# A change to a kernel

A Trainium2 kernel in raw Bass. Each change is traced through the code before it is run; then its result is given, and at the end why.

## The inputs

From the reference program:

~~~python
D_MODEL = 2048
BATCH = 1
SEQ = 512
DEPTH = 1
DEC_BATCH = 8
DEC_SEQ = 4
PAST_LEN = 4096
PAGE_SIZE = 128
N_META = 16
NORM_EPS = 1e-6
A_WIDTH = D_MODEL
A_HEAD = 64
A_HEADS = A_WIDTH // A_HEAD
DECAY_LORA = max(32, int(round(1.8 * D_MODEL ** 0.5 / 32)) * 32)
AAA_LORA = max(32, int(round(1.8 * D_MODEL ** 0.5 / 32)) * 32)
LNX_EPS = 64e-5
B_HEADS = 4
B_KDIM = D_MODEL // 2
B_VDIM = D_MODEL
B_HK = B_KDIM // B_HEADS
B_HV = B_VDIM // B_HEADS
GATE_LORA = 16
GATE_TAU = 16.0
CHUNK = 64
SHIFT_COLS = 3 * A_WIDTH + DECAY_LORA + AAA_LORA
SHIFT_SPLITS = (A_WIDTH, 2 * A_WIDTH, 3 * A_WIDTH, 3 * A_WIDTH + DECAY_LORA)
REST_SIZES = (A_WIDTH, B_KDIM, B_KDIM, B_VDIM, GATE_LORA, B_VDIM, D_MODEL, D_MODEL)
REST_SPLITS = tuple(int(i) for i in np.cumsum(REST_SIZES)[:-1])
N_COLS = SHIFT_COLS + sum(REST_SIZES)
kernel_name = "hybrid_rwkv7_gla_gated_decoder_step"
_drawn_inputs = setup_inputs
def setup_inputs(seed: int = 0) -> dict:
    key = jax.random.key(seed)
    ks = jax.random.split(key, 24)
    nrm = lambda k, s, sc: jax.random.normal(k, s, jnp.float32) * sc
    D = D_MODEL
    return {
        "x_prompt": nrm(ks[0], (BATCH, SEQ, D), 1.0),
        "x_sample": nrm(ks[1], (DEC_BATCH, DEC_SEQ, D), 1.0),
        "state_rwkv": nrm(ks[2], (DEPTH, DEC_BATCH, A_HEADS, A_HEAD, A_HEAD), 0.5),
        "state_shift": nrm(ks[3], (DEPTH, DEC_BATCH, SHIFT_COLS), 1.0),
        "state_gla": nrm(ks[4], (DEPTH, DEC_BATCH, B_HEADS, B_HK, B_HV), 1.0),
        "meta_tokens": nrm(ks[5], (N_META, D), 1.0),
        "norm_pre": 1.0 + nrm(ks[6], (DEPTH, D), 0.05),
        "w_in": nrm(ks[7], (DEPTH, D, N_COLS), D ** -0.5),
        "rwkv_mu": jax.random.uniform(ks[8], (DEPTH, SHIFT_COLS), jnp.float32, 0.0, 1.0),
        "rwkv_w0": jax.random.uniform(ks[9], (DEPTH, A_WIDTH), jnp.float32, -6.0, 0.0),
        "rwkv_w2": nrm(ks[10], (DEPTH, DECAY_LORA, A_WIDTH), DECAY_LORA ** -0.5),
        "rwkv_a0": nrm(ks[11], (DEPTH, A_WIDTH), 0.1),
        "rwkv_a2": nrm(ks[12], (DEPTH, AAA_LORA, A_WIDTH), AAA_LORA ** -0.5),
        "rwkv_k_k": 0.85 + nrm(ks[13], (DEPTH, A_WIDTH), 0.05),
        "rwkv_k_a": 1.0 + nrm(ks[14], (DEPTH, A_WIDTH), 0.05),
        "rwkv_r_k": nrm(ks[15], (DEPTH, A_HEADS, A_HEAD), 0.1),
        "rwkv_lnx_w": 1.0 + nrm(ks[16], (DEPTH, A_WIDTH), 0.05),
        "rwkv_lnx_b": nrm(ks[17], (DEPTH, A_WIDTH), 0.01),
        "gla_gk_w2": nrm(ks[18], (DEPTH, GATE_LORA, B_KDIM), GATE_LORA ** -0.5),
        "gla_gk_b": nrm(ks[19], (DEPTH, B_KDIM), 0.1),
        "gla_norm_w": 1.0 + nrm(ks[20], (DEPTH, B_HV), 0.05),
        "w_out": nrm(ks[21], (DEPTH, D, D), D ** -0.5),
        "norm_post": 1.0 + nrm(ks[22], (DEPTH, D), 0.05),
    }
def setup_inputs(seed=0):
    import zlib
    import numpy as np
    out = dict(_drawn_inputs(seed))
    spreads = {}
    factors = {'rwkv_lnx_b': 8.0}
    for name, (base, spread) in spreads.items():
        noise = np.random.default_rng([zlib.crc32(name.encode()), seed]).standard_normal(out[name].shape)
        drawn = base * np.exp(spread * noise) if base else spread * noise
        out[name] = __import__('jax').numpy.asarray(drawn.astype(out[name].dtype))
    for name, factor in factors.items():
        out[name] = (out[name] * factor).astype(out[name].dtype)
    return out
~~~

## The kernel

This version passes the check below. Parts that the changes do not touch are left out, as marked.

~~~python
from contextlib import ExitStack
from itertools import chain
import numpy as np
import concourse.bass as bass
from concourse import mybir
F32 = mybir.dt.float32
F32R = mybir.dt.float32r
I32 = mybir.dt.int32
ACT = mybir.ActivationFunctionType
ALU = mybir.AluOpType
MUL, ADD, SUB, MIN, MAX = ALU.mult, ALU.add, ALU.subtract, ALU.min, ALU.max
ds = bass.ds
P = 128
D = 2048
KT = D // P
META, SEQ, NSEQ, TS = 16, 512, 8, 4
TP = META + SEQ
T = TP + NSEQ * TS
TOK = T - META
HALF = T // 2
C = 64
# ... lines 22 to 27 stand in the diff
GN = GF + 1
HEAD, LORA, GLORA = 64, 96, 16
SHIFT = 3 * D + 2 * LORA
NPAIR = D // P
BH, BK_, BV = 4, 256, 512
# ... lines 33 to 40 left out
ZW = 1 + TP + NSEQ * (TS + 1)
DV, DS, DG = 55, 11, 5
DED = 2
DCV, DCS, DCG = 66, 24, 3
# ... lines 45 to 47 left out
        self.sem, self.name, self.per = ctx.enter_context(nc.semaphore(name)), name, per
        self.count = self.bias = 0
    def next(self, i):
        self.count += 1
        return self.at(i, self.count)
    def at(self, i, k):
        assert k + self.bias > 0, self.name
        return i * self.per + (k + self.bias)
# ... lines 56 to 59 left out
def build(nc, x_prompt, x_sample, state_rwkv, state_shift, state_gla, meta_tokens, norm_pre, w_in, rwkv_mu, rwkv_w0,
# ... lines 61 to 63 left out
    with ctx:
        def sb(name, shape, dt=F32):
            return ctx.enter_context(nc.sbuf_tensor(name, shape, dt))
        def sig(name, per=0):
            return Signal(ctx, nc, name, per)
        psum = ctx.enter_context(nc.psum_tensor("psum", [P, 8, 512], F32))
        bank = [psum[:, n, :] for n in range(8)]
# ... lines 71 to 75 left out
        ident = sb("ident", [P, P])
# ... lines 77 to 110 left out
        class Projection:
# ... lines 112 to 138 left out
            def steps(self, pe, i, t, width=P, first=0, tokens=HALF):
                for half in range(2):
                    cols = slice(first + half * tokens, first + (half + 1) * tokens)
                    for k in range(KT):
# ... lines 143 to 149 left out
                        mm = pe.matmul(out, lo, act_hi[:, k, cols], start=False, stop=(k == KT - 1))
# ... lines 151 to 158 left out
        ar = Arena()
# ... lines 160 to 166 left out
        a_pool, a_ones, a_eps = sig("a_pool"), sig("a_ident"), sig("a_eps")
        v_order, s_order = sig("a_vector"), sig("a_scalar")
        waited = sig("waited")
        rows_of = [P, P, P, P, LAST]
        with nc.Block() as block:
            @block.sync
            def _(sp):
# ... lines 174 to 185 left out
                for t, cols in enumerate(((3 * D, COL_GLO), (3 * D + LORA,))):
                    for half in range(2):
                        sp.wait_ge(pb.lo.sem, pb.lo.at(0, 2 * t - 1 + half))
                        for n, col in enumerate(cols):
                            width, rows = (GLORA if n else LORA), slice(half * D // 2, (half + 1) * D // 2)
# ... lines 191 to 193 left out
            def _(pool):
# ... lines 195 to 197 left out
                pool.affine_select(out=ident[:, :], in_=ident[:, :], compare_op=ALU.not_equal, fill=1.0, base=0,
                                   pattern=[[-1, P]], channel_multiplier=1).then_inc(a_ones.sem, 1)
# ... lines 200 to 311 left out
            def _(pe):
                pe.wait_ge(a_ones.sem, 1)
                for t in range(5):
                    n = rows_of[t]
                    pe.wait_ge(a_xs.sem, t + 1)
                    for g in range(4):
                        if t:
                            pe.wait_ge(a_lo.sem, 4 * (t - 1) + g + 1)
                        for k in range(4):
                            mm = pe.transpose(bank[g][:, k * P:k * P + n], x_in[t][0:n, (4 * g + k) * P:(4 * g + k + 1) * P],
# ... lines 322 to 332 left out
        def to_shift_buffer(eng, i, mine, proj, t, z, n=P, halves=(0, 1)):
# ... lines 334 to 341 left out
            nc.scalar.copy(z[0:n, 1 + HALF:1 + TP], bank[1][0:n, 0:TP - HALF]).then_inc(mine.sem, 1)
            eng.wait_ge(mine.sem, mine.next(i))
            nc.scalar.copy(shift_buffers(z)[0:n, :, 1:], bank[1][0:n, TP - HALF:HALF].rearrange("p (s t) -> p s t", s=NSEQ)).then_inc(proj.evacuated.sem, 1)
            eng.wait_ge(proj.evacuated.sem, proj.evacuated.next(i))
        def token_shift(eng, i, mine, z, out, mu, n=P, done=None, scratch=None):
# ... lines 347 to 349 left out
            eng.tensor_tensor(seqs(scratch)[0:n], z5[0:n, :, 0:TS], z5[0:n, :, 1:], SUB).then_inc(mine.sem, 1)
            eng.wait_ge(mine.sem, mine.next(i))
            eng.scalar_tensor_tensor(out=out[0:n, 0:TP], in0=scratch[0:n, 0:TP], scalar=mu, in1=z[0:n, 1:1 + TP],
                                          op0=MUL, op1=ADD).then_inc(mine.sem, 1)
            eng.wait_ge(mine.sem, mine.next(i))
            signal = done or mine
            eng.scalar_tensor_tensor(out=seqs(out)[0:n], in0=seqs(scratch)[0:n], scalar=mu, in1=z5[0:n, :, 1:],
                                          op0=MUL, op1=ADD).then_inc(signal.sem, 1)
            eng.wait_ge(signal.sem, signal.next(i))
# ... lines 359 to 365 stand in the diff
            def _(pool):
                mine, i = g_order, 0
# ... lines 368 to 373 left out
                for t in range(2):
# ... lines 375 to 377 left out
                    pool.tensor_copy(shift_out[0:LORA, 48 + t, 1:9], shift_buffers(zb_[t])[0:LORA, :, TS]).then_inc(saved.sem, 1)
                    pool.wait_ge(saved.sem, saved.next(i))
            @block.scalar
            def _(act):
                mine, i = s_order, 0
                pb.split_hi(act, 0, mine, 1, widths[1], landed=48)
                for half in range(2):
                    act.wait_ge(pb.half.sem, pb.half.at(i, half + 1))
                    nc.scalar.copy(gate_low[:, half * HALF:(half + 1) * HALF], bank[half][LORA:LORA + GLORA, 0:HALF]).then_inc(mine.sem, 1)
# ... lines 387 to 405 left out
        ar = Arena()
# ... lines 407 to 411 left out
        v_rows = ar(GN, BV)
        qk = [ar(T) for _ in range(2)]
        exp_ = [ar(T) for _ in range(2)]
        q_s = exp_
        att = ar(GN, GC)
# ... lines 417 to 438 stand in the diff
        lora_first = ar.at - BK_
# ... lines 440 to 445 stand in the diff
            return own_signals[-1]
        scope = ctx.enter_context(ExitStack())
# ... lines 448 to 452 left out
        def load_rwkv(sp, i, t):
            col = TILES[t % 6] + t // 6 * P
            pd.load(sp, i, t, lambda h: w_in[0, h * D // 2:(h + 1) * D // 2, ds(i * P + col, P)])
        v_order, s_order, g_order = own("c_vector", DCV), own("c_scalar", DCS), own("c_pool", DCG)
        v_first, s_first = own("c_vector_first"), own("c_scalar_first")
        o_all = arena[:, o_first:o_first + 4 * T].rearrange("p (n t) -> p n t", n=4)
        gk_done, gk_x, gk_abs, gk_ln = own("c_gk_done", 2), own("c_gk_x", 2), own("c_gk_abs", 2), own("c_gk_ln", 2)
        level_diff, level_exp, level_ready = own("c_level_diff", 14), own("c_level_exp", 14), own("c_level_ready", 7)
        level_done, level_taken = own("c_level_done", 8), own("c_level_taken", 8)
        b_exp, kd_diff, kd_exp, kd_ready, kd_turned, kd_rows_ready = (own("c_" + n, 2) for n in (
            "b_exp", "kd_diff", "kd_exp", "kd_ready", "kd_turned", "kd_rows"))
# ... lines 464 to 470 stand in the diff
        rows8_done, v_8_ready, kd_8_ready, o_rows_done, o_rows_ready = (own("c_" + n, 1) for n in (
            "rows8_done", "v_8", "kd_8", "o_rows_done", "o_rows"))
# ... lines 473 to 480 stand in the diff
            n = T if level <= TS else TP if level <= TAIL else NF * C
            return x[:, 0:n].rearrange("p (n h u) -> p n h u", h=2, u=level // 2)
        def span_ends(x):
            return ((x[:, 0:GF * GC].rearrange("p (c t) -> p c t", c=GF), slice(0, GF)),
                    (x[:, GF * GC:TP].unsqueeze(1), slice(GF, GN)), (seqs(x), slice(GN, GN + NSEQ)))
# ... lines 486 to 489 left out
        with nc.Block() as block:
            @block.sync
            def _(sp):
                sp.sem_inc(pc.lo.sem, 2)
                def load(i, t):
                    n = t % 12
                    first, step, n = ((COL_K, BK_, n), (COL_Q, BK_, n - 2), (COL_V, BV, n - 4), (COL_ZB, BV, n - 8))[
# ... lines 497 to 510 left out
            def _(pool):
                def load_gate(at):
                    pool.dma_start(gk_w[LORA:LORA + GLORA, :], gla_gk_w2[0, :, at]).then_inc(load_gk.sem, 16)
                load_gate(slice(0, BK_))
                def load_lora(at):
                    for n, w in enumerate((rwkv_w2, rwkv_a2)):
                        pool.dma_start(lora_w[n][0:LORA, :], w[0, :, at]).then_inc(load_low.sem, 16)
                load_lora(slice(0, P))
# ... lines 519 to 530 stand in the diff
                            pool.affine_select(out=m, in_=m, compare_op=ALU.is_ge, fill=0.0, base=base,
                                               pattern=[[-sign * level, GC // level], [0, level // 2]], channel_multiplier=sign).then_inc(mine.sem, 1)
                            pool.wait_ge(mine.sem, mine.next(i))
                pool.memset(member_c, 1.0).then_inc(mine.sem, 1)
                pool.wait_ge(mine.sem, mine.next(i))
                pool.memset(pick, 0.0).then_inc(mine.sem, 1)
                pool.wait_ge(mine.sem, mine.next(i))
                pool.memset(place, 0.0).then_inc(mine.sem, 1)
# ... lines 539 to 549 stand in the diff
                    pool.wait_ge(mine.sem, mine.next(i))
                    pool.affine_select(out=place[rows], in_=place[rows], compare_op=ALU.not_equal, fill=1.0, base=0,
                                       pattern=[[-1, NSEQ * TS]], channel_multiplier=1).then_inc(mine.sem, 1)
# ... lines 553 to 555 left out
                pool.memset(v_rows[:, GF, :], 0.0).then_inc(mine.sem, 1)
# ... lines 557 to 559 left out
                pool.memset(span_start[:, 0:GF * GC].rearrange("p (c t) -> p c t", c=GF)[:, :, C:C + 1], 1.0).then_inc(mine.sem, 1)
# ... lines 561 to 565 left out
                for n in range(2):
                    pool.memset(q_tail[n], 0.0).then_inc(mine.sem, 1)
                    pool.wait_ge(mine.sem, mine.next(i))
                pool.sem_inc(stored.sem, 1)
                def head_of(i, last=False):
# ... lines 571 to 578 stand in the diff
                        pool.wait_ge(gk_done.sem, gk_done.at(i, 2))
                        pool.sem_inc(waited.sem, 1)
                        load_gate(ds(i * BK_ + BK_, BK_))
                    for n in range(2):
                        pool.wait_ge(q_s_ready.sem, q_s_ready.at(i, n + 1))
                        pool.sem_inc(waited.sem, 1)
                        pool.tensor_copy(q_tail[n][:, 0:TAIL], q_s[n][:, MAIN:TP]).then_inc(mine.sem, 1)
                        pool.wait_ge(mine.sem, mine.next(i))
                        pool.sem_inc(waited.sem, 1)
                        signal = tails_ready if n else mine
# ... lines 589 to 614 stand in the diff
                    pool.sem_inc(stored.sem, 1)
                    mine.close()
# ... lines 617 to 620 left out
            def _(act):
                act.sem_inc(pc.half.sem, 3)
                act.sem_inc(tail_root.sem, 1)
                activation, copy = nc.scalar.activation, nc.scalar.copy
# ... lines 625 to 667 left out
                def head_of(i, last=False):
# ... lines 669 to 759 left out
                    gate_of(3, 1)
                    if last:
# ... lines 762 to 768 stand in the diff
                            act.wait_ge(sq_added.sem, sq_added.at(i, n - 1))
                        activation(qk[min(n, 1)][:, 0:MAIN], o_g[n][:, 0:MAIN], ACT.Square).then_inc(squared.sem, 1)
# ... lines 771 to 773 left out
                    activation(exp_[0][:, 0:MAIN], bank[3], ACT.Sqrt, scale=16.0 / BV, bias=tiny[:, 3:4]).then_inc(root.sem, 1)
                    act.wait_ge(root.sem, root.next(i))
# ... lines 776 to 787 stand in the diff
                    activation(sq_tail[:, 0:4 * LAST].rearrange("p (n t) -> p n t", n=4), o_all[:, :, MAIN:T], ACT.Square).then_inc(tail_squared.sem, 1)
                    act.wait_ge(tail_squared.sem, tail_squared.next(i))
# ... lines 790 to 799 left out
                    activation(rs_tail, bank[3][:, 0:LAST], ACT.Sqrt, scale=16.0 / BV, bias=tiny[:, 3:4]).then_inc(tail_root.sem, 1)
# ... lines 801 to 808 left out
            def _(dve):
                tt, stt = dve.tensor_tensor, dve.scalar_tensor_tensor
# ... lines 811 to 815 left out
                def gate_scan(i, mine, head, n):
                    dve.wait_ge(gk_ln.sem, gk_ln.at(i, 2 * head + n + 1))
                    stt(out=exp_[n], in0=b_g[n], scalar=0.0, in1=qk[n], op0=MIN, op1=SUB).then_inc(mine.sem, 1)
                    dve.wait_ge(mine.sem, mine.next(i))
                    dve.tensor_tensor_scan(b_g[n], span_start, exp_[n], 0.0, MUL, ADD).then_inc(mine.sem, 1)
# ... lines 821 to 832 left out
                def head_of(i, last=False):
                    restart()
# ... lines 835 to 841 stand in the diff
                        dve.copy_predicated(att[:, 0:GF, :], bc(m, GF).bitcast(I32), bank[2].rearrange("p (c t) -> p c t", c=GF)).then_inc(signal.sem, 1)
                        dve.wait_ge(signal.sem, signal.next(i))
                        if w:
                            dve.sem_inc(waited.sem, 1)
                            dve.copy_predicated(att[0:w, GF, 0:w], m[0:w, 0:w].bitcast(I32), bank[3][0:w, 0:w]).then_inc(level_taken.sem, 1)
                            dve.wait_ge(level_taken.sem, level_taken.next(i))
                    def diff(level):
                        L = LEVELS[level]
                        for n in range(2):
                            b = blocks(b_g[n], L).rearrange("p n h u -> p n (h u)")
                            mid = b[:, :, L // 2 - 1:L // 2]
                            tt(blocks(exp_[n], L).rearrange("p n h u -> p n (h u)"), b, mid.to_broadcast(list(b.shape)), SUB).then_inc(level_diff.sem, 1)
                            dve.wait_ge(level_diff.sem, level_diff.next(i))
                    def factors(level):
                        L = LEVELS[level]
                        for n in range(2):
                            dve.wait_ge(level_exp.sem, level_exp.at(i, 2 * level + n - 1))
                            for h, x in enumerate((k_g[n], q_g[n])):
                                signal = level_ready if n and h else mine
                                tt(blocks(qk[n], L)[:, :, h, :], blocks(exp_[n], L)[:, :, h, :], blocks(x, L)[:, :, h, :], MUL).then_inc(signal.sem, 1)
                                dve.wait_ge(signal.sem, signal.next(i))
                    def rows(n):
# ... lines 864 to 870 left out
                    def gate(n, half):
                        dve.wait_ge(gate_tanh.sem, gate_tanh.at(i, 2 * n + half + 1))
                        pc.evacuated.count = 2 * (8 + n) + half
                        if half:
                            stt(out=gz_tail[:, n, :], in0=gz[n][:, MAIN:T], scalar=1.0, in1=bank[1][:, MAIN - HALF:HALF], op0=ADD, op1=MUL).then_inc(mine.sem, 1)
                            dve.wait_ge(mine.sem, mine.next(i))
                        cols = slice(HALF, MAIN) if half else slice(0, HALF)
                        stt(out=gz[n][:, cols], in0=gz[n][:, cols], scalar=1.0, in1=bank[half][:, 0:cols.stop - cols.start], op0=ADD, op1=MUL).then_inc(pc.evacuated.sem, 1)
                        dve.wait_ge(pc.evacuated.sem, pc.evacuated.next(i))
                    def state(c):
# ... lines 881 to 884 left out
                        for n in range(2):
                            signal = s_ready if n else mine
                            if c:
                                stt(out=gstate[c % 2][:, n, :], in0=gstate[(c - 1) % 2][:, n, :], scalar=ends[:, n, c:c + 1],
                                    in1=bank[b + n], op0=MUL, op1=ADD).then_inc(signal.sem, 1)
# ... lines 890 to 909 stand in the diff
                        stt(out=o, in0=o, scalar=params[:, NORM_W + n:NORM_W + n + 1], in1=exp_[0][:, 0:MAIN], op0=MUL, op1=MUL).then_inc(mine.sem, 1)
                        dve.wait_ge(mine.sem, mine.next(i))
                        tt(o, o, gz[n][:, 0:MAIN], MUL).then_inc(signal.sem, 1)
                        dve.wait_ge(signal.sem, signal.next(i))
                    def more(t):
                        if not last:
                            pc.split_lo(dve, i, mine, t)
                        elif t < 15:
# ... lines 918 to 962 left out
                    for n in range(2):
                        dve.wait_ge(kd_exp.sem, kd_exp.at(i, n + 1))
                        tt(qk[n], qk[n], k_g[n], MUL).then_inc(kd_ready.sem, 1)
# ... lines 966 to 977 left out
                    gate(3, 0)
                    state(3)
# ... lines 980 to 989 stand in the diff
                        tt(qk[0][:, 0:MAIN], qk[0][:, 0:MAIN], qk[1][:, 0:MAIN], ADD).then_inc(sq_added.sem, 1)
                        dve.wait_ge(sq_added.sem, sq_added.next(i))
                    seq_state(0)
                    seq_state(1)
                    dve.wait_ge(root.sem, root.at(i, 1))
# ... lines 995 to 1011 stand in the diff
                        for n in range(2):
                            gate_abs(i, 1, n)
# ... lines 1014 to 1020 left out
                    tt(gz_tail, gz_tail, params[:, NORM_W:NORM_W + 4].unsqueeze(2).to_broadcast([P, 4, LAST]), MUL).then_inc(mine.sem, 1)
# ... lines 1022 to 1030 left out
            def _(pe):
                pe.sem_inc(pc.evacuated.sem, 2)
                mm, tr = pe.matmul, pe.transpose
                def gate_logits(i, head, n):
# ... lines 1035 to 1043 stand in the diff
                    m.then_inc(gk_done.sem, 1)
                fill = pc.steps(pe, 0, 0)
                for _ in range(16):
                    next(fill)
                gate_logits(0, 0, 0)
                gate_logits(0, 0, 1)
                for _ in fill:
# ... lines 1051 to 1063 left out
                def head_of(i, last=False):
                    fill = chain(*(pc.steps(pe, i, t) for t in range(4, 12 if last else 16)), rwkv_tiles() if last else ())
                    def run(n):
                        for _ in range(n):
                            next(fill, None)
# ... lines 1069 to 1124 left out
                    kv = lambda n: slice(n * P, (n + 1) * P)
                    for c in range(GN):
# ... lines 1127 to 1133 left out
                        if c:
                            pe.wait_ge(s_ready.sem, s_ready.at(i, c))
                            pe.sem_inc(waited.sem, 1)
                        if c == GF:
                            break
                        if c >= 2:
                            pe.wait_ge(o_read.sem, o_read.at(i, c - 1))
                            pe.sem_inc(waited.sem, 1)
                        for n in range(4):
                            out = bank[2 + c % 2][:, n * GC:(n + 1) * GC]
                            if c:
                                for k in range(2):
                                    mm(out, gstate[(c - 1) % 2][:, k, kv(n)], q_s[k][:, c * GC:(c + 1) * GC], start=(k == 0), stop=False)
                            m = mm(out, v_rows[:, c, kv(n)], att[:, c, :], start=(c == 0), stop=True)
                        m.then_inc(o_done.sem, 1)
                        run(18)
# ... lines 1150 to 1158 stand in the diff
                    pe.sem_inc(waited.sem, 1)
                    pe.wait_ge(tails_ready.sem, tails_ready.at(i, 1))
                    pe.sem_inc(waited.sem, 1)
# ... lines 1162 to 1196 stand in the diff
                        mm(o8[n][:, TAIL:LAST], o_rows8[:, kv(n)], place, start=False, stop=False, skip_group_check=True)
                    for n in range(4):
                        m = mm(o8[n], v_rows[:, GF, kv(n)], att[:, GF, 0:LAST], start=False, stop=True, skip_group_check=True)
                    m.then_inc(o_done.sem, 1)
                    if not last:
                        gate_logits(i, 1, 0)
                        run(6)
                        gate_logits(i, 1, 1)
# ... lines 1205 to 1210 stand in the diff
                    for _ in fill:
                        pass
# ... lines 1213 to 1233 left out
        ar = Arena()
        ar.at = 2 * ZW
# ... lines 1236 to 1239 left out
        ar.at = early
# ... lines 1241 to 1243 left out
        ar.at = early
# ... lines 1245 to 1247 left out
        ar.at = middle
# ... lines 1249 to 1268 left out
        v_order, s_order, g_order = sig("d_vector", DV), sig("d_scalar", DS), sig("d_pool", DG)
# ... lines 1270 to 1285 left out
        y_state, y_ready, s_done, s_ready = sig("d_y_state", 1), sig("d_y_ready", 1), sig("d_s_done", NF), sig("d_s_ready", NF)
        uv8_ready = sig("d_uv8", 2)
        s8_done, s8_next = sig("d_s8_done", 1), sig("d_s8_next", 1)
        mean_done, centred, squared, var_done, root = sig("d_mean_done", 1), sig("d_centred", 1), sig("d_squared", 1), sig("d_var_done", 1), sig("d_root", 1)
        merged = sig("d_merged", 1)
        out_turned, out_read = sig("d_out_turned", 3), sig("d_out_read", 3)
        load_s8, load_ob = sig("d_load_s8", 16 * NSEQ), sig("d_load_ob", 16)
# ... lines 1293 to 1337 left out
        with nc.Block() as block:
# ... lines 1339 to 1349 left out
            def _(pool):
# ... lines 1351 to 1379 left out
                for half in range(2):
                    rows = slice(64 * half, 64 * half + 64)
                    for n in range(2):
                        m = causal[rows, n, :].rearrange("p (a t) -> p a t", a=2)
                        pool.affine_select(out=m, in_=m, compare_op=ALU.is_ge, fill=0.0, base=-1, pattern=[[1, 2], [1, C]],
                                           channel_multiplier=-1).then_inc(mine.sem, 1)
                        pool.wait_ge(mine.sem, mine.next(i))
                    for a in range(2):
                        m = causal[rows, 1, a * C:a * C + TAIL]
                        pool.affine_select(out=m, in_=m, compare_op=ALU.is_ge, fill=0.0, base=TAIL - 1, pattern=[[0, TAIL]],
                                           channel_multiplier=-1).then_inc(mine.sem, 1)
                        pool.wait_ge(mine.sem, mine.next(i))
                        m = causal[rows, 1, a * C + TAIL:(a + 1) * C].rearrange("p (g u) -> p g u", u=TS)
                        pool.affine_select(out=m, in_=m, compare_op=ALU.is_ge, fill=0.0, base=-TAIL,
                                           pattern=[[-TS, 12], [0, TS]], channel_multiplier=1).then_inc(mine.sem, 1)
# ... lines 1395 to 1403 left out
                for half in range(2):
                    rows = slice(64 * half, 64 * half + 64)
                    for n in range(2):
                        m = lower[rows, n, :]
                        pool.affine_select(out=m, in_=m, compare_op=ALU.is_ge, fill=0.0, base=-1, pattern=[[-1, C]],
                                           channel_multiplier=1).then_inc(mine.sem, 1)
                        pool.wait_ge(mine.sem, mine.next(i))
                    m = lower[rows, 1, 0:TAIL]
                    pool.affine_select(out=m, in_=m, compare_op=ALU.is_ge, fill=0.0, base=TAIL - 1, pattern=[[0, TAIL]],
                                       channel_multiplier=-1).then_inc(mine.sem, 1)
                    pool.wait_ge(mine.sem, mine.next(i))
                    m = lower[rows, 1, TAIL:C].rearrange("p (g u) -> p g u", u=TS)
                    pool.affine_select(out=m, in_=m, compare_op=ALU.is_ge, fill=0.0, base=TAIL + TS - 1,
                                       pattern=[[TS, 12], [0, TS]], channel_multiplier=-1).then_inc(mine.sem, 1)
# ... lines 1418 to 1873 left out
                    def run(n):
                        for _ in range(n):
                            next(fill, None)
# ... lines 1877 to 2079 left out
        ar = Arena()
# ... lines 2081 to 2087 left out
        v_order, s_order, a_order = sig("e_vector"), sig("e_scalar"), sig("e_scalar_loop", 6)
# ... lines 2089 to 2258 left out
        p_gla=(1, 1, BH, BK_, BV), s_rwkv=(1, NSEQ, 2 * NPAIR, HEAD, HEAD), s_shift=(1, NSEQ, SHIFT), s_gla=(1, NSEQ, BH, BK_, BV))
# ... lines 2260 to 2267 left out
~~~

## The check

Each version is built for the chip and then run in the instruction-level simulator with its race detector on. The run must end, and the outputs must be finite and agree with the reference within bounds. A version can fail by a data race, a semaphore race, a deadlock, NaN or inf, wrong values, a read of memory that it has not written, or a refusal by the build. The simulator fills memory that was never written with NaN and refuses most reads of bytes that still belong to an earlier tile.

## Change 1, to the kernel above

~~~diff
--- before.py
+++ after.py
@@ -22,6 +22,7 @@
 NC = 9
 NF = 8
 TAIL = TP - NF * C
+NPAIRS = NSEQ // 2
 LAST = T - NF * C
 GC = 128
 GF = 4
@@ -359,7 +360,7 @@
         ar = Arena()
         zb_ = [ar(ZW) for _ in range(2)]
         scratch = ar(T)
-        v_order, s_order, g_order = sig("b_vector"), sig("b_scalar"), sig("b_pool")
+        g_order = a_pool
         seeded, shifted, saved = sig("b_seeded"), sig("b_shifted"), sig("b_saved")
         with nc.Block() as block:
             @block.gpsimd
@@ -417,22 +418,22 @@
         kd_rows = ar(GN, BK_)
         span_start = ar(T)
         sq_tail = ar(BK_)
-        kd_seq = [sq_tail[0:64, n * P:(n + 1) * P] for n in range(2)]
-        kd_8 = ar(P)[0:64]
+        kd_pair = [sq_tail[:, n * P:(n + 1) * P] for n in range(2)]
+        kd_8 = ar(P)
         q_own = [arena[:, at:at + NSEQ * (NSEQ * TS + TS)].rearrange("p (s x) -> p s x", s=NSEQ)[:, :, 0:TS]
                  for at in (ar.at, ar.at + NSEQ * NSEQ * TS)]
         q_pad = ar(2, NSEQ, NSEQ * TS)
-        pick, place = ar(64)[0:LAST], ar(NSEQ * TS)[0:64]
+        pick, place = ar(P)[0:LAST], ar(NSEQ * TS)
         gstate = [ar(2, BV) for _ in range(2)]
-        sstate = [ar(2, BV) for _ in range(3)]
+        sstate = [ar(2, BV) for _ in range(3)] + [gstate[(GF - 1) % 2]]
         q_tail = [ar(LAST) for _ in range(2)]
         ends = ar(2, GN + NSEQ)
-        level_mask = ar(8, GC)
-        member_c = ar(NSEQ)
+        level_mask = ar(7, GC)
+        member_c = ar(NPAIRS)
         ones = ar(P)
         gz_tail = ar(4, LAST)
-        v_8 = exp_[1][0:64, 0:BV]
-        o_rows8 = qk[1][0:64, 0:BV]
+        v_8 = exp_[1][:, 0:BV]
+        o_rows8 = qk[1][:, 0:BV]
         rs_tail = ar(LAST)
         gk_w = ar(BK_)
         lora_w = [gk_w[:, n * P:(n + 1) * P] for n in range(2)]
@@ -440,6 +441,7 @@
         LEVELS = (1, 2, 4, 8, 16, 32, 64, 128)
         MAIN = NF * C
         LAST_HEAD = BH - 1
+        SEQ_BANKS = ((4, 5), (7, 3))
         own_signals = []
         def own(name, per=0):
             own_signals.append(Signal(scope, nc, name, per))
@@ -464,7 +466,8 @@
         q_s_ready, ends_ready, tails_ready = own("c_q_s", 2), own("c_ends", 2), own("c_tails", 1)
         v_turned, v_rows_ready = own("c_v_turned", 4), own("c_v_rows", 4)
         o_done, o_read, ds_done, s_ready = own("c_o_done", GN), own("c_o_read", GN), own("c_ds_done", GN), own("c_s_ready", GN)
-        kd_seq_ready, ds8_done, s8_next = (own("c_" + n, NSEQ) for n in ("kd_seq", "ds8_done", "s8_next"))
+        kd_pair_ready, ds8_done, s8_next = own("c_kd_pair", NPAIRS), own("c_ds8_done", NPAIRS), own("c_s8_next", NSEQ)
+        o8_begun = own("c_o8_begun", 1)
         gate_tanh = own("c_gate_tanh", 8)
         squared, sq_added, sq_summed, root, gates_used = own("c_squared", 4), own("c_squares_added", 3), own("c_square_summed", 1), own("c_root", 1), own("c_gates_used", 1)
         tail_squared, tail_summed, tail_root, merged = own("c_tail_squared", 1), own("c_tail_summed", 1), own("c_tail_root", 1), own("c_merged", 1)
@@ -473,8 +476,8 @@
         stored = own("c_stored", 1)
         stored.bias, tail_root.bias = 1, 1
         load_gk, load_low = sig("c_load_gk", 16), sig("d_load_low", 32)
-        load_s8 = [sig(f"c_load_state{n}", 16 * len(range(n, NSEQ, 3))) for n in range(3)]
-        store_s8 = [sig(f"c_store_state{n}", 16 * len(range(n, NSEQ, 3))) for n in range(3)]
+        load_s8 = [sig(f"c_load_state{n}", 16 * NSEQ // 4) for n in range(4)]
+        store_s8 = [sig(f"c_store_state{n}", 16 * NSEQ // 4) for n in range(4)]
         store_ob, store_p = sig("c_store_ob", 64), sig("c_store_p", 16)
         masks = own("c_masks")
         def blocks(x, level):
@@ -519,12 +522,9 @@
                 mine, i = masks, 0
                 pool.memset(level_mask, 0.0).then_inc(mine.sem, 1)
                 pool.wait_ge(mine.sem, mine.next(i))
-                m = level_mask[:, 0, :]
-                pool.affine_select(out=m, in_=m, compare_op=ALU.not_equal, fill=1.0, base=0, pattern=[[-1, GC]], channel_multiplier=1).then_inc(mine.sem, 1)
-                pool.wait_ge(mine.sem, mine.next(i))
                 for n, level in enumerate(LEVELS):
                     if n:
-                        m = level_mask[:, n, :].rearrange("p (n h u) -> p n h u", h=2, u=level // 2)[:, :, 1, :]
+                        m = level_mask[:, n - 1, :].rearrange("p (n h u) -> p n h u", h=2, u=level // 2)[:, :, 1, :]
                         pool.memset(m, 1.0).then_inc(mine.sem, 1)
                         pool.wait_ge(mine.sem, mine.next(i))
                         for sign, base in ((1, 0), (-1, level // 2 - 1)):
@@ -539,11 +539,11 @@
                 pool.wait_ge(mine.sem, mine.next(i))
                 pool.memset(q_pad, 0.0).then_inc(mine.sem, 1)
                 pool.wait_ge(mine.sem, mine.next(i))
-                for n in range(2):
+                for n in range(4):
                     rows = slice(32 * n, 32 * n + 32)
-                    for sign, base in ((1, 0), (-1, TS - 1)):
+                    for sign, base in ((1, -TS * (n // 2)), (-1, TS * (n // 2) + TS - 1)):
                         pool.affine_select(out=member_c[rows], in_=member_c[rows], compare_op=ALU.is_ge, fill=0.0, base=base,
-                                           pattern=[[-sign * TS, NSEQ]], channel_multiplier=sign).then_inc(mine.sem, 1)
+                                           pattern=[[-sign * 2 * TS, NPAIRS]], channel_multiplier=sign).then_inc(mine.sem, 1)
                         pool.wait_ge(mine.sem, mine.next(i))
                     pool.affine_select(out=pick[:, rows], in_=pick[:, rows], compare_op=ALU.not_equal, fill=1.0, base=-TAIL,
                                        pattern=[[-1, NSEQ * TS]], channel_multiplier=1).then_inc(mine.sem, 1)
@@ -571,8 +571,8 @@
                     restart()
                     mine = g_order
                     def load_state(s):
-                        pool.dma_start(sstate[s % 3], state_gla[0, s, ds(i, 1)].rearrange("h (n k) v -> k (h n) v", n=2)).then_inc(
-                            load_s8[s % 3].sem, 16)
+                        pool.dma_start(sstate[s % 4], state_gla[0, s, ds(i, 1)].rearrange("h (n k) v -> k (h n) v", n=2)).then_inc(
+                            load_s8[s % 4].sem, 16)
                     for s in range(3):
                         load_state(s)
                     if not last:
@@ -589,26 +589,29 @@
                         pool.tensor_copy(q_own[n], seqs(q_s[n])).then_inc(signal.sem, 1)
                         pool.wait_ge(signal.sem, signal.next(i))
                         pool.sem_inc(waited.sem, 1)
+                    pool.wait_ge(o8_begun.sem, o8_begun.at(i, 1))
+                    pool.sem_inc(waited.sem, 1)
+                    pool.wait_ge(s_ready.sem, s_ready.at(i, GN))
+                    pool.sem_inc(waited.sem, 1)
+                    load_state(3)
+                    pool.dma_start(p_gla[0, 0, ds(i, 1)].rearrange("h (n k) v -> k (h n) v", n=2), gstate[GF % 2]).then_inc(store_p.sem, 16)
                     for s in range(NSEQ):
                         pool.wait_ge(s8_next.sem, s8_next.at(i, s + 1))
                         pool.sem_inc(waited.sem, 1)
-                        pool.dma_start(s_gla[0, s, ds(i, 1)].rearrange("h (n k) v -> k (h n) v", n=2), sstate[s % 3]).then_inc(
-                            store_s8[s % 3].sem, 16)
-                        if s == 0:
-                            pool.wait_ge(s_ready.sem, s_ready.at(i, GN))
-                            pool.sem_inc(waited.sem, 1)
-                            pool.dma_start(p_gla[0, 0, ds(i, 1)].rearrange("h (n k) v -> k (h n) v", n=2), gstate[GF % 2]).then_inc(store_p.sem, 16)
-                        elif s < NSEQ - 2:
-                            pool.wait_ge(store_s8[(s - 1) % 3].sem, store_s8[(s - 1) % 3].at(i, 16 * ((s - 1) // 3 + 1)))
-                            pool.sem_inc(waited.sem, 1)
-                            load_state(s + 2)
+                        pool.dma_start(s_gla[0, s, ds(i, 1)].rearrange("h (n k) v -> k (h n) v", n=2), sstate[s % 4]).then_inc(
+                            store_s8[s % 4].sem, 16)
+                        if s in (1, 3):
+                            for before in (s - 1, s):
+                                pool.wait_ge(store_s8[before].sem, store_s8[before].at(i, 16))
+                                pool.sem_inc(waited.sem, 1)
+                                load_state(before + 4)
                     pool.wait_ge(merged.sem, merged.at(i, 1))
                     pool.sem_inc(waited.sem, 1)
                     for n in range(4):
                         pool.dma_start(ob_dram[ds(4 * i + n, 1)].rearrange("a p t -> (a p) t"), o_g[n]).then_inc(store_ob.sem, 16)
                     pool.wait_ge(store_p.sem, store_p.at(i, 16))
                     pool.sem_inc(waited.sem, 1)
-                    for n in range(3):
+                    for n in range(4):
                         pool.wait_ge(store_s8[n].sem, store_s8[n].at(i, store_s8[n].per))
                         pool.sem_inc(waited.sem, 1)
                     pool.wait_ge(store_ob.sem, store_ob.at(i, 64))
@@ -762,7 +765,7 @@
                         act.sem_inc(pd.half.sem, 2)
                     more(13)
                     act.wait_ge(rows8_done.sem, rows8_done.at(i, 1))
-                    copy(v_8, bank[6][0:64]).then_inc(v_8_ready.sem, 1)
+                    copy(v_8, bank[6]).then_inc(v_8_ready.sem, 1)
                     act.wait_ge(v_8_ready.sem, v_8_ready.next(i))
                     for n in range(4):
                         if n >= 2:
@@ -776,12 +779,12 @@
                     next_tile(12, 1)
                     more(14)
                     next_tile(13, 0)
+                    act.wait_ge(o_rows_done.sem, o_rows_done.at(i, 1))
+                    copy(o_rows8, bank[6]).then_inc(o_rows_ready.sem, 1)
+                    act.wait_ge(o_rows_ready.sem, o_rows_ready.next(i))
                     next_tile(13, 1)
                     more(15)
                     next_tile(14, 0)
-                    act.wait_ge(o_rows_done.sem, o_rows_done.at(i, 1))
-                    copy(o_rows8, bank[6][0:64]).then_inc(o_rows_ready.sem, 1)
-                    act.wait_ge(o_rows_ready.sem, o_rows_ready.next(i))
                     act.wait_ge(o_done.sem, o_done.at(i, GN))
                     copy(o_all[:, :, MAIN:T], bank[2][:, 0:4 * LAST].rearrange("p (n t) -> p n t", n=4)).then_inc(o_read.sem, 1)
                     act.wait_ge(o_read.sem, o_read.next(i))
@@ -835,7 +838,7 @@
                     mine = v_order
                     def take(level):
                         dve.wait_ge(level_done.sem, level_done.at(i, level + 1))
-                        m = level_mask[:, level, :]
+                        m = level_mask[:, level - 1, :] if level else ident[:, :]
                         w = LAST if LEVELS[level] <= TS else TAIL if LEVELS[level] <= TAIL else 0
                         dve.sem_inc(waited.sem, 1)
                         signal = mine if w else level_taken
@@ -890,20 +893,20 @@
                             else:
                                 dve.tensor_copy(gstate[0][:, n, :], bank[b + n]).then_inc(signal.sem, 1)
                             dve.wait_ge(signal.sem, signal.next(i))
-                    def seq_rows(s):
-                        if s > 1:
-                            dve.wait_ge(ds8_done.sem, ds8_done.at(i, s - 1))
-                        dve.tensor_scalar(kd_seq[s % 2], kd_8, member_c[0:64, s:s + 1], None, MUL).then_inc(kd_seq_ready.sem, 1)
-                        dve.wait_ge(kd_seq_ready.sem, kd_seq_ready.next(i))
+                    def pair_rows(p):
+                        if p > 1:
+                            dve.wait_ge(ds8_done.sem, ds8_done.at(i, p - 1))
+                        dve.tensor_scalar(kd_pair[p % 2], kd_8, member_c[:, p:p + 1], None, MUL).then_inc(kd_pair_ready.sem, 1)
+                        dve.wait_ge(kd_pair_ready.sem, kd_pair_ready.next(i))
                     def seq_state(s):
-                        dve.wait_ge(ds8_done.sem, ds8_done.at(i, s + 1))
+                        dve.wait_ge(ds8_done.sem, ds8_done.at(i, s // 2 + 1))
                         for n in range(2):
                             signal = s8_next if n else mine
-                            stt(out=sstate[s % 3][:, n, :], in0=sstate[s % 3][:, n, :], scalar=ends[:, n, GN + s:GN + s + 1],
-                                in1=bank[4 + n], op0=MUL, op1=ADD).then_inc(signal.sem, 1)
+                            stt(out=sstate[s % 4][:, n, :], in0=sstate[s % 4][:, n, :], scalar=ends[:, n, GN + s:GN + s + 1],
+                                in1=bank[SEQ_BANKS[s % 2][n]], op0=MUL, op1=ADD).then_inc(signal.sem, 1)
                             dve.wait_ge(signal.sem, signal.next(i))
-                        if s + 2 < NSEQ:
-                            seq_rows(s + 2)
+                        if s in (1, 3):
+                            pair_rows(s // 2 + 2)
                     def merge(n):
                         signal = gates_used if n == 3 else mine
                         o = o_g[n][:, 0:MAIN]
@@ -980,10 +983,10 @@
                     state(4)
                     gate(3, 1)
                     dve.wait_ge(rows8_done.sem, rows8_done.at(i, 1))
-                    dve.tensor_copy(kd_8, bank[7][0:64, 0:P]).then_inc(kd_8_ready.sem, 1)
+                    dve.tensor_copy(kd_8, bank[7][:, 0:P]).then_inc(kd_8_ready.sem, 1)
                     dve.wait_ge(kd_8_ready.sem, kd_8_ready.next(i))
-                    seq_rows(0)
-                    seq_rows(1)
+                    pair_rows(0)
+                    pair_rows(1)
                     more(13)
                     for n in range(1, 4):
                         dve.wait_ge(squared.sem, squared.at(i, n + 1))
@@ -995,17 +998,17 @@
                     dve.reciprocal(exp_[0][:, 0:MAIN], exp_[0][:, 0:MAIN]).then_inc(mine.sem, 1)
                     dve.wait_ge(mine.sem, mine.next(i))
                     seq_state(2)
+                    seq_state(3)
                     merge(0)
                     merge(1)
                     more(14)
-                    seq_state(3)
+                    seq_state(4)
+                    seq_state(5)
                     merge(2)
                     merge(3)
-                    seq_state(4)
-                    seq_state(5)
                     seq_state(6)
+                    seq_state(7)
                     more(15)
-                    seq_state(7)
                     more(16)
                     if not last:
                         dve.wait_ge(o_done.sem, o_done.at(i, GN))
@@ -1035,9 +1038,9 @@
                     if n == 0:
                         pe.wait_ge(load_gk.sem, load_gk.at(i, 16 * head + 16))
                         pe.sem_inc(waited.sem, 1)
-                    elif head:
-                        pe.wait_ge(s8_next.sem, s8_next.at(i, NSEQ))
-                        pe.sem_inc(waited.sem, 1)
+                        if head:
+                            pe.wait_ge(s8_next.sem, s8_next.at(i, NSEQ))
+                            pe.sem_inc(waited.sem, 1)
                     for half in range(2):
                         m = mm(bank[6 - 2 * n + half][:, 0:HALF], gk_w[LORA:LORA + GLORA, n * P:(n + 1) * P], gate_low[:, half * HALF:(half + 1) * HALF],
                                start=True, stop=True)
@@ -1150,9 +1153,9 @@
                     run(4)
                     pe.wait_ge(s_ready.sem, s_ready.at(i, GF))
                     pe.sem_inc(waited.sem, 1)
-                    mm(bank[6][0:64], pick, v_rows[0:LAST, GF, :], start=True, stop=True)
-                    for n in range(2):
-                        m = mm(bank[7][32 * n:32 * n + 32, 0:P], pick[:, 32 * n:32 * n + 32], kd_rows[0:LAST, GF, kv(n)], start=True, stop=True)
+                    mm(bank[6], pick, v_rows[0:LAST, GF, :], start=True, stop=True)
+                    for n in range(4):
+                        m = mm(bank[7][32 * n:32 * n + 32, 0:P], pick[:, 32 * n:32 * n + 32], kd_rows[0:LAST, GF, kv(n % 2)], start=True, stop=True)
                     m.then_inc(rows8_done.sem, 1)
                     run(6)
                     pe.wait_ge(o_read.sem, o_read.at(i, GF - 1))
@@ -1162,35 +1165,46 @@
                     o8 = [bank[2][:, n * LAST:(n + 1) * LAST] for n in range(4)]
                     for n in range(4):
                         for k in range(2):
-                            mm(o8[n], gstate[(GF - 1) % 2][:, k, kv(n)], q_tail[k], start=(n == 0 and k == 0), stop=False, skip_group_check=True)
+                            m = mm(o8[n], gstate[(GF - 1) % 2][:, k, kv(n)], q_tail[k], start=(n == 0 and k == 0), stop=False, skip_group_check=True)
+                    m.then_inc(o8_begun.sem, 1)
                     pe.wait_ge(v_8_ready.sem, v_8_ready.at(i, 1))
                     pe.sem_inc(waited.sem, 1)
-                    for s in range(NSEQ):
-                        pe.wait_ge(load_s8[s % 3].sem, load_s8[s % 3].at(i, 16 * (s // 3 + 1)))
+                    for p in range(NPAIRS):
+                        for s in (2 * p, 2 * p + 1):
+                            pe.wait_ge(load_s8[s % 4].sem, load_s8[s % 4].at(i, 16 * (s // 4 + 1)))
+                            pe.sem_inc(waited.sem, 1)
+                        for odd in range(2):
+                            for n in range(2):
+                                at, s = 32 * (2 * odd + n), 2 * p + odd
+                                m = mm(bank[6][at:at + 32], q_pad[:, n, s, :], sstate[s % 4][:, n, :], start=(p == 0), stop=(p == NPAIRS - 1))
+                        if p == NPAIRS - 1:
+                            m.then_inc(o_rows_done.sem, 1)
+                        pe.wait_ge(kd_pair_ready.sem, kd_pair_ready.at(i, p + 1))
                         pe.sem_inc(waited.sem, 1)
-                        for n in range(2):
-                            m = mm(bank[6][32 * n:32 * n + 32], q_pad[:, n, s, :], sstate[s % 3][:, n, :], start=(s == 0), stop=(s == NSEQ - 1))
-                        if s == NSEQ - 1:
-                            m.then_inc(o_rows_done.sem, 1)
-                        pe.wait_ge(kd_seq_ready.sem, kd_seq_ready.at(i, s + 1))
-                        pe.sem_inc(waited.sem, 1)
-                        if s:
-                            pe.wait_ge(s8_next.sem, s8_next.at(i, s))
+                        if p:
+                            pe.wait_ge(s8_next.sem, s8_next.at(i, 2 * p))
                             pe.sem_inc(waited.sem, 1)
                         else:
                             pe.wait_ge(s_ready.sem, s_ready.at(i, GN))
                             pe.sem_inc(waited.sem, 1)
-                        for n in range(2):
-                            rows = slice(32 * n, 32 * n + 32)
-                            m = mm(bank[4 + n], kd_seq[s % 2][rows], v_8[rows], start=True, stop=True)
+                            pe.wait_ge(o_read.sem, o_read.at(i, GF))
+                            pe.sem_inc(waited.sem, 1)
+                        if p == 1:
+                            pe.wait_ge(root.sem, root.at(i, 1))
+                            pe.sem_inc(waited.sem, 1)
+                        for odd in range(2):
+                            for n in range(2):
+                                rows = slice(32 * (2 * odd + n), 32 * (2 * odd + n) + 32)
+                                m = mm(bank[SEQ_BANKS[odd][n]], kd_pair[p % 2][rows], v_8[rows], start=True, stop=True)
                         m.then_inc(ds8_done.sem, 1)
-                        if s == 1:
+                        run(10)
+                        if p == 0:
                             pe.wait_ge(sq_added.sem, sq_added.at(i, 3))
                             pe.sem_inc(waited.sem, 1)
-                            pe.wait_ge(o_read.sem, o_read.at(i, GF))
+                            pe.wait_ge(s8_next.sem, s8_next.at(i, 2))
                             pe.sem_inc(waited.sem, 1)
                             mm(bank[3], ones, qk[0][:, 0:MAIN], start=True, stop=True).then_inc(sq_summed.sem, 1)
-                        run(9)
+                        run(8)
                     pe.wait_ge(o_rows_ready.sem, o_rows_ready.at(i, 1))
                     pe.sem_inc(waited.sem, 1)
                     for n in range(4):
@@ -1205,6 +1219,9 @@
                         run(4)
                     pe.wait_ge(tail_squared.sem, tail_squared.at(i, 1))
                     pe.sem_inc(waited.sem, 1)
+                    if last:
+                        pe.wait_ge(s8_next.sem, s8_next.at(i, NSEQ))
+                        pe.sem_inc(waited.sem, 1)
                     for n in range(4):
                         m = mm(bank[3][:, 0:LAST], ones, sq_tail[:, n * LAST:(n + 1) * LAST], start=(n == 0), stop=(n == 3))
                     m.then_inc(tail_summed.sem, 1)
~~~

### Trace

1. The hunks in order.
   - `NPAIRS = NSEQ // 2` is 4.
   - Phase b drops three semaphores. `g_order = a_pool`, and `v_order`, `s_order` stay those of phase a.
   - `kd_pair`, `kd_8`, `place`, `v_8`, `o_rows8` become 128 partitions. `pick` becomes 128 columns. `sstate[3]` aliases `gstate[1]`. `level_mask` has 7 slots and `member_c` 4 columns.
   - `SEQ_BANKS = ((4, 5), (7, 3))`. Semaphores `kd_pair_ready`, `ds8_done` (4 per head), `o8_begun` (1), and four each of `load_s8`, `store_s8`.
   - Pool: masks, `member_c`, `pick`, `place` in four groups, and a new load and store order.
   - Scalar: 128-row copies, with `o_rows8` moved earlier.
   - Vector: `ident` for level 0, `pair_rows`, `seq_state` on four slots and four banks, reordered calls.
   - Tensor: `s8_next` wait moved in `gate_logits`, four-group matmuls, the pair loop, and a wait before the last tail sum.

2. Phase b orders. With `per` 0, `at` gives `k + bias`, so a reused Signal works if every earlier increment went through `next`. `v_order` and `s_order` are ordinary order signals. Does `a_pool.count` equal its semaphore value when phase b starts? Lines 195 to 197, where the first memset and its wait stand, are left out. Had they waited on a literal number, phase b's Pool waits would be early by that many. The neighbouring `pe.wait_ge(a_ones.sem, 1)` is literal, so this stays a risk that the printed lines do not settle. The names `v_order`, `s_order` in phase b still resolve, and phase c rebinds all three.

3. Space. In words per partition: `pick` +64, `level_mask` -128, `member_c` -4, so net -68. `kd_8` and `place` keep their width. Semaphores: phase b gives up three; `load_s8`, `store_s8` and `o8_begun` add three. Neither grows.

4. Masks. For n = 1..7 slots 0..6 are filled; `take` reads `level - 1`, or `ident` for level 0. `ident` is written in phase a's block as the same 128 by 128 F32 identity the old slot 0 held. The closing line is `m = level_mask[:, level - 1, :] if level else ident[:, :]`.

5. `member_c`. Group n, row x, pair p keeps 1 where x - 8p - 4(n//2) >= 0 and -x + 8p + 4(n//2) + 3 >= 0. For n = 2, p = 1 that is x = 12..15, the tokens of sequence 3 = 2p + 1. For n = 0, p = 3 it is 24..27, sequence 6. `pick` repeats the 32-token selection from row 16 in each group, and `place` is four stacked identities. LAST is 48, so `pick` has K = 48 and M = 128. All were memset whole beforehand. The hidden consumer of `masks` cannot be checked for a count; the increments grow by 7.

6. Rows to pairs. `bank[6]` gets 128 rows of v. `bank[7]` group n gets `kv(n % 2)`, so group 2*odd + k holds half k. The state matmul uses `rows` 32*(2*odd + n), with K = 32 at 0, 32, 64 or 96. The Trainium skill's tensor-engine page allows those four tile positions. The four row tiles write four different banks, 4, 5, 7 and 3, which also keeps the PSUM rule about row tiles sharing a bank.

7. `o_rows`. Each quadrant of `bank[6]` gets one matmul per pair, with `start` at p = 0 and `stop` at p = 3. The zero region is bank by quadrant in the Trainium skill's PSUM page, so the four starts do not clear each other. The v rows in that bank were read before `v_8_ready`. `place` sums four groups, even and odd sequences of both k halves. Each `q_pad` block holds only its own four tokens, so the sum is right.

8. Bank 7. `kd_8` is copied out before `pair_rows(0)`, so `kd_pair_ready.at(i, 1)` orders the first overwrite. Later, `gate_logits(i, 1, 0)` uses banks 6 and 7; its `s8_next` wait for NSEQ now comes at n = 0, before either. Banks 4 and 5 at n = 1 follow it.

9. Bank 3. Output chunk 3 lived there; `o_read.at(i, GF)` precedes p = 0. `seq_state(1)` reads it, then `s8_next` 2 precedes the square sum. The sqrt reads the sum, and `root` precedes p = 1. p = 2 waits for 4 and p = 3 for 6. The tail sum follows `s8_next` 8, through `gate_logits` or through the new `if last` wait. Each reuse is closed.

10. `sstate[3]`. Does the load overwrite a live `gstate[1]`? Its last readers are the `o8` matmuls, closed by `o8_begun`, and `state(4)`, closed by `s_ready.at(i, GN)`. Both are waited before `load_state(3)`. The prompt result is in `gstate[0]`, stored as `gstate[GF % 2]`. The head's end waits `store_s8` for all four slots before `stored`. `state(0)` of the next head already overwrites `gstate[0]`, which is itself a stored buffer; the vector wait on `stored` lies in left-out lines.

11. Slot reuse. Pool stores s = 0, 1, waits 16 on each, and loads 4, 5. At s = 3 it does 6, 7. Tensor waits `load_s8` at 16 and then 32, matching per = 32. The matmul reads of the old state precede `ds8_done` on the tensor queue, where matmuls complete in order, and `seq_state` waits on that before updating in place. `kd_pair[0]` is rewritten for p = 2 after `ds8_done` 1, and `kd_pair[1]` for p = 3 after 2. Pool's `mine` count stays 3 = DCG.

12. Buffers widened in partition. `v_8` covers columns 0..511 of `exp_[1]`; Pool's reads of `q_s` lie at 512 and above, and the tensor reads precede `rows8_done` on its own queue. `o_rows8` overwrites `qk[1]`, last read by the square adds; tensor passed `sq_added` 3 in p = 0, before `o_rows_done`. `sq_tail` is overwritten only after `o_done` at GN, after every `kd_pair` read.

13. Deadlock. Vector does the square adds, states 0 and 1, waits root, then 2 and 3. Tensor at p = 0 posts `ds8_done` 1, runs 10, waits `sq_added` 3 and `s8_next` 2, sums; scalar makes root; p = 1 goes on. Pool's load 3 needs only `o8_begun` and `state(4)`. No ring there.

14. Moved scalar copy. It now blocks before `next_tile(13, 1)`. `o_rows_done` needs p = 2 finished, hence `s8_next` 4, which precedes `more(14)` on vector. Tensor has then run 54 fill steps since p = 0, against 63 formerly. At 32 steps a tile, and with tile 11 finished before p = 0 by `gate(3, 1)`, that reaches the second half of tile 13. That needs tile 12 evacuated, and `next_tile(12, 1)` stands earlier. Tile 14's second half, at 80 steps, would be the first to need 13's second half; about 26 unseen lead steps would be required. `more(14)` on vector formerly had 36 steps available and now 54. No cycle appears.

15. Weighing. The riskiest new access is `load_state(3)` into `gstate[1]`, closed by `pool.wait_ge(o8_begun.sem, o8_begun.at(i, 1))` with the `s_ready` wait after it. No printed line shows a fault. The remaining doubts are the count of `a_pool`, the hidden `masks` wait and the fill lead. The first would mean an early Pool wait. The forecast is a pass.

Verdict before the run: it passes the check (chance of passing: 77 in 100).

### Result

The version passed the check. It also gave the right result on a Trainium2 chip.

## Why change 1 passed

A near version failed with a data race:

~~~text
PsumBankConflict: PSUM bank conflict (core 0): PE WRITE(psum) and the earlier DVE READ(psum) both use PSUM bank 3, partitions 0-31, and nothing orders them: the earlier instruction is DVE instruction #703 and engine PE is only synchronized with DVE instructions through #695.
[cut]
~~~

From that version to this one:

~~~diff
--- before.py
+++ after.py
@@ -361,5 +361,5 @@
         zb_ = [ar(ZW) for _ in range(2)]
         scratch = ar(T)
-        v_order, s_order, g_order = sig("b_vector"), sig("b_scalar"), sig("b_pool")
+        g_order = a_pool
         seeded, shifted, saved = sig("b_seeded"), sig("b_shifted"), sig("b_saved")
         with nc.Block() as block:
@@ -477,6 +477,6 @@
         stored.bias, tail_root.bias = 1, 1
         load_gk, load_low = sig("c_load_gk", 16), sig("d_load_low", 32)
-        load_s8 = [own(f"c_load_state{n}", 16 * NSEQ // 4) for n in range(4)]
-        store_s8 = [own(f"c_store_state{n}", 16 * NSEQ // 4) for n in range(4)]
+        load_s8 = [sig(f"c_load_state{n}", 16 * NSEQ // 4) for n in range(4)]
+        store_s8 = [sig(f"c_store_state{n}", 16 * NSEQ // 4) for n in range(4)]
         store_ob, store_p = sig("c_store_ob", 64), sig("c_store_p", 16)
         masks = own("c_masks")
@@ -1220,4 +1220,7 @@
                     pe.wait_ge(tail_squared.sem, tail_squared.at(i, 1))
                     pe.sem_inc(waited.sem, 1)
+                    if last:
+                        pe.wait_ge(s8_next.sem, s8_next.at(i, NSEQ))
+                        pe.sem_inc(waited.sem, 1)
                     for n in range(4):
                         m = mm(bank[3][:, 0:LAST], ones, sq_tail[:, n * LAST:(n + 1) * LAST], start=(n == 0), stop=(n == 3))
~~~

The place most easily broken is PSUM bank 3 in the last head. `SEQ_BANKS = ((4, 5), (7, 3))` now makes the vector engine read bank 3 in every odd `seq_state`, the final time in `seq_state(7)`. The tensor engine later rewrites that bank with the tail sum `mm(bank[3][:, 0:LAST], ones, ...)`.

At p = 3 the tensor engine waits only for `s8_next` 6. In the other heads `gate_logits(i, 1, 0)` then waits for `s8_next` at NSEQ, but `if not last` skips that call in the last head. `tail_squared` comes from the scalar engine and does not stand for `seq_state(7)`. The added `if last:` wait on `s8_next.at(i, NSEQ)` closes the gap.

The near version lacks it, and its message names a PE write and DVE read #703 on bank 3, with PE synchronized only through #695. Most likely #703 is the n = 1 read in `seq_state(7)`; the message does not name the source lines.

The rule is in both the message and the Trainium skill's PSUM page: two engines on one bank and quadrant must be ordered. Before the change, `in1=bank[4 + n]` kept these reads off bank 3. The version with the wait also gave the right result on the chip; no chip run of the near version is shown.

The trace in hindsight. Step 9 decided it: it followed bank 3 through each reuse and closed the tail sum "through `gate_logits` or through the new `if last` wait", the line the near version lacks. Step 15 ranked `load_state(3)` as riskiest, while the near version's run exposed bank 3. Steps 2, 5 and 14 rested on left-out lines: the `a_pool` count, the hidden `masks` consumer, and the lead of the fill steps. The simulator pass settles all three for the checker.

To carry over. When a change moves an engine's reads to another PSUM bank, follow that bank to the next access by another engine, read or write, on every branch, and check that a wait reached only under `if not last` has a counterpart in the last trip if the access it guards still runs there.
